# A change to a kernel

A Trainium2 kernel in raw Bass. Each change is traced through the code before it is run; then its result is given, and at the end why.

## The inputs

From the reference program:

~~~python
D_MODEL = 1024
BATCH = 1
SEQ = 256
DEPTH = 2
HEAD_DIM = 64
NA_HEADS = 8
DIFF_HEADS = 4
GQA_Q_HEADS = 8
GQA_KV_HEADS = 2
BRANCH_WIDTH = 512
N_BRANCHES = 3
D_FF = 2816
GRID_W = 64
NA_WIN_ROWS = 8
NA_WIN_COLS = 16
WINDOW = 128
BLOCK = 128
T5_BUCKETS = 32
T5_MAX_DIST = 128
T5_HEADS = DIFF_HEADS + GQA_Q_HEADS
NEG_INF = -1e30
EPS = 1e-6
PROJ_SPLITS = (
    NA_HEADS * HEAD_DIM, NA_HEADS * HEAD_DIM, NA_HEADS * HEAD_DIM,
    DIFF_HEADS * 2 * HEAD_DIM, DIFF_HEADS * 2 * HEAD_DIM, DIFF_HEADS * 2 * HEAD_DIM,
    GQA_Q_HEADS * HEAD_DIM, GQA_KV_HEADS * HEAD_DIM, GQA_KV_HEADS * HEAD_DIM,
)
W_IN_COLS = sum(PROJ_SPLITS)
PROJ_OFFSETS = tuple(sum(PROJ_SPLITS[:i + 1]) for i in range(len(PROJ_SPLITS) - 1))
DEPTH_2 = 1
CTX_LEN = 256
ATTN_HEADS = 8
ATTN_KV_HEADS = 2
GQA_GROUP = ATTN_HEADS // ATTN_KV_HEADS
RET_HEADS = 4
RET_QK_DIM = 64
RET_V_DIM = 128
ATTN_WIDTH = ATTN_HEADS * HEAD_DIM
RET_WIDTH = RET_HEADS * RET_V_DIM
PROJ_DIM = sum(PROJ_SIZES)
def setup_inputs(seed=0):
    out = dict(first_inputs(seed))
    for name, value in second_inputs(seed + 1).items():
        if name != "x":
            out[name + "_2"] = value
    return out
def setup_inputs(seed=0):
    import zlib
    import numpy as np
    out = dict(_drawn_inputs(seed))
    spreads = {}
    factors = {'b_gate': 8.0,
     'na_rpb': 3.671,
     'diff_subln_g': 3.543,
     'gqa_sink': 8.0,
     'b_ada_2': 5.007,
     'norm1_g_2': 3.627,
     'attn_q_norm_2': 8.0,
     'attn_k_norm_2': 8.0,
     'ret_gn_g_2': 5.542,
     'ret_gn_b_2': 8.0,
     'norm2_g_2': 3.077,
     'moe_b_grp_2': 8.0,
     'moe_b_exp_2': 7.673}
    for name, (base, spread) in spreads.items():
        noise = np.random.default_rng([zlib.crc32(name.encode()), seed]).standard_normal(out[name].shape)
        drawn = base * np.exp(spread * noise) if base else spread * noise
        out[name] = jnp.asarray(drawn.astype(out[name].dtype))
    for name, factor in factors.items():
        out[name] = (out[name] * factor).astype(out[name].dtype)
    return out
~~~

## The kernel

This version passes the check below. Parts that the changes do not touch are left out, as marked.

~~~python
import math
from contextlib import ExitStack
import numpy as np
import concourse.bass as bass
from concourse import mybir
ALU = mybir.AluOpType
ACT = mybir.ActivationFunctionType
F32 = mybir.dt.float32
FR = mybir.dt.float32r
U32 = mybir.dt.uint32
I32 = mybir.dt.int32
AX = mybir.AxisListType
P = 128
T = 256
TT = T // P
D = 1024
KD = D // P
# ... lines 18 to 20 left out
HD = 64
# ... lines 22 to 31 left out
BLOCKS = -(-((T * TOP_K + EXPERTS * (SLOTS - 1)) // SLOTS) // QUAD) * QUAD
# ... lines 33 to 35 left out
OFF = 16384.0
ZONE = 4 * (2304 + 22 * 256 + 12 * 256 + 16 * 256 + 3072 + 4608 + 2048 + 1024)
RAW = 6
# ... lines 39 to 45 stand in the diff
for _name, _n in (("ident", P), ("anti", P), ("na_mask", 64), ("rope_cos", T), ("rope_sin", T),
                  ("rope_turn", P), ("head_ones", P), ("distance", 2 * T), ("iota8", 8),
                  ("lam_init", 2), ("ada_sum", 2), ("bucket", 512), ("window", 512)):
# ... lines 49 to 60 left out
def constants():
    c = np.zeros((P, CONST_N + 3 * P), np.float32)
# ... lines 63 to 73 left out
    row, col = (t // 64).astype(np.float32), (t % 64).astype(np.float32)
# ... lines 75 to 178 left out
    for pair in range(BLOCKS // 2):
# ... lines 180 to 197 left out
def build(nc, I, out):
    ctx = ExitStack()
    with ctx:
        def sb(name, shape, dt=F32):
            return ctx.enter_context(nc.sbuf_tensor(name, shape, dt))
        def ev(name):
            return ctx.enter_context(nc.semaphore(name))
        ps = ctx.enter_context(nc.psum_tensor("ps", [P, 8, 512], F32))
        with nc.sbuf_tensor("ring_over", [P, RING_OVER, LONG], F32) as ring_over:
            pass
        W = sb("W", [P, RAW, PIECE])
        WH = sb("WH", [P, PAIRS, PIECE], FR)
# ... lines 210 to 215 stand in the diff
        C = sb("C", [P, CONST_KEPT])
        ones = sb("ones", [P, P])
# ... lines 218 to 223 stand in the diff
        es = sb("es", [P, 4, 2])
        rc = sb("rc", [P, 4, 2])
        sink = sb("sink", [P, 16])
        neglam = sb("neglam", [P, 2])
# ... lines 228 to 233 left out
        lf = sb("lf", [P, 8])
        lf256 = sb("lf256", [P, 8])
        MOD = sb("MOD", [P, 48, 2])
# ... lines 237 to 242 stand in the diff
        lrow = sb("lrow", [1, 40])
        fold = sb("fold", [P, 40])
        LGE = sb("LGE", [P, TT, 40])
# ... lines 246 to 256 left out
        with nc.sbuf_tensor("hl_place", [P, LONG], F32) as hl_place:
            pass
        hl = sb("hl", [P, KD, T], FR)
        def zone(*wanted):
            with ExitStack() as place_of:
                return [place_of.enter_context(nc.sbuf_tensor(*w)) for w in wanted]
        V, QK, yT, gT, Z, T5, S, PT, hh = zone(
            ("V", [P, TT, 1152], F32), ("QK", [P, 22, T], F32), ("yT", [P, 12, T], F32), ("gT", [P, 16, T], F32),
            ("Z", [P, NA_H, 6 * 64], F32), ("T5", [P, 12, 3 * P], F32), ("S", [P, 4, 2 * T], F32),
# ... lines 266 to 269 left out
        mix_h = zone(("mix_h", [P, KD, T], FR))[0]
        mix_l = zone(("up_to_mix_l", [P, TT * 1152 + 22 * T], F32), ("mix_l", [P, KD, T], FR))[1]
        hid_h, hid_l = zone(("hid_h", [P, 2, 2 * T], FR), ("hid_l", [P, 2, 2 * T], FR))
        hT = zone(("gap", [P, ZONE // 4], F32), ("hT", [P, KD, T], F32))[1]
# ... lines 274 to 283 left out
        flat = lambda a: a.rearrange("p a b -> p (a b)")
# ... lines 285 to 295 left out
        cT = gT[:, 8:16, :]
        _, QK_r, yT_r = zone(("before_QK", [P, TT * 1152], F32), ("QK_r", [P, 22, T], FR), ("yT_r", [P, 12, T], FR))
        y_high = (*(yT_r[:, k, :] for k in range(4)), *(QK_r[:, 12 + k, :] for k in range(4)), *(yT_r[:, 8 + k, :] for k in range(4)))
        y_low = (*(QK_r[:, 4 + k, :] for k in range(4)), *(yT_r[:, 4 + k, :] for k in range(4)), *(QK_r[:, 16 + k, :] for k in range(4)))
        nT = flat(T5[:, :, :])[:, 0:2048].rearrange("p (k t) -> p k t", k=KD)
        hc_l = zone(("up_to_yT", [P, TT * 1152 + 22 * T], F32), ("hc_l", [P, KD, T], FR))[1]
        hc_h = zone(("up_to_VR", [P, TT * 1152 + 50 * T + NA_H * 6 * 64 + 2048], F32), ("hc_h", [P, KD, T], FR))[1]
        Dm = gT[:, :, :].rearrange("p (h k) t -> p h k t", h=4)
        VR = flat(T5[:, :, :])[:, 0:2048].rearrange("p (a n) -> p a n", a=4)
        VA = flat(V[:, :, :])[:, 0:512].rearrange("p (a n) -> p a n", a=4)
        raw = flat(Z[:, :, :]).rearrange("p (a n) -> p a n", a=6)
        WG = PT[:, 0, :].rearrange("p (k n) -> p k n", k=KD)
        tmpD = flat(mT[:, :, :])[:, 0:512]
# ... lines 309 to 316 left out
            return vec[:, VEC[name][0] + k:VEC[name][0] + k + 1]
        def cols(name):
            at, n = VEC[name]
# ... lines 320 to 326 stand in the diff
        t5_rep = nc.dram_tensor("t5_rep", (12, P, 512), F32, kind="Internal").ap()
        def load_na(queue, l):
            for half in range(2):
                first = l * NA_H * NA_SHIFTS * NA_ROW + (1 - half) * P + NA_SHIFTS - 1
                for h in range(NA_H):
                    src = bass.AP(tensor=na_rep.tensor, offset=first + h * NA_SHIFTS * NA_ROW,
# ... lines 333 to 335 left out
        mod_scr = nc.dram_tensor("mod_scr", (D,), F32, kind="Internal").ap()
        gate_scr = nc.dram_tensor("gate_scr", (D,), F32, kind="Internal").ap()
# ... lines 338 to 342 left out
        raw_loaded = [ev(f"raw_loaded{i}") for i in range(RAW)]
# ... lines 344 to 354 left out
        work_ready = ev("work_ready")
# ... lines 356 to 362 left out
        smax = ev("row_max_ready")
# ... lines 364 to 374 left out
        merge_free = ev("branch_product_read")
# ... lines 376 to 379 left out
        gate_ready = ev("tanh_ready")
        yn_ready = ev("diff_norm_ready")
        m_ready = ev("merged_ready")
        mix_high = ev("merged_high_ready")
        mix_low = ev("merged_low_ready")
# ... lines 385 to 410 left out
        ring_loaded = [ev(f"ring_loaded{i}") for i in range(RING)]
# ... lines 412 to 416 left out
        wg_ready = ev("router_scaled")
        lrow_ready = ev("logit_bias_row")
# ... lines 419 to 425 stand in the diff
        route_e = ev("route_exp")
        route = ev("route_ready")
# ... lines 428 to 452 left out
        def piece_place(i):
            if i < moe_at:
                return W[:, i % RAW, :], raw_loaded[i % RAW], 16 * (i // RAW + 1)
            n = (i - moe_at) % RING
            if n < RING_OVER:
                tile = ring_over[:, n, :]
# ... lines 459 to 465 stand in the diff
                return False
            return n < used + free or (n < used + ahead and split_at[n] - RAW < split_at[max(used - 3, 0)])
# ... lines 468 to 470 left out
        def piece_source(kind, key, c, half):
# ... lines 472 to 479 left out
            elif kind in ("moe_gate", "moe_up"):
                w = I["moe_w_gate_2" if kind == "moe_gate" else "moe_w_up_2"][0, bass.ds(key, 1)]
                return w.rearrange("o (p k) n -> p (o k) n", k=KD)[:, 4 * c:4 * c + 4, :]
            elif kind == "moe_down":
                w = I["moe_w_down_2"][0, bass.ds(key, 1)]
# ... lines 485 to 490 left out
        def _(sp):
# ... lines 492 to 495 left out
            def spread(dst, src, n):
                row = bass.AP(tensor=src.tensor, offset=0, ap=[[0, P], [1, n]])
                sp.dma_start(dst, row).then_inc(loads, 16)
# ... lines 499 to 526 left out
            def first_experts(pieces):
                for n in pieces:
                    if n == RING_RAW:
                        sp.wait_ge(pair_used, len(split_at))
                    if n == RING_OVER:
# ... lines 532 to 543 stand in the diff
                    kind, e, c, half = plan[moe_at + n]
# ... lines 545 to 556 stand in the diff
                            load_ada(u)
                    if kind == "w_o" and half == 0 and c % 2 == 0:
                        load_ada(first_ada(key, 1) + c // 2)
# ... lines 560 to 562 left out
                    back = i - (RING if i >= moe_at else RAW)
# ... lines 564 to 573 left out
                    if plan[i] == ("w_in2", 0, CHUNK[ORDER[0]], 0):
                        sp.dma_start(moe_const[:, :], I["consts"][:, CONST_MOE:]).then_inc(moe_load, 16)
                        sp.wait_ge(m_ready, KD * DEPTH)
                        sp.dma_start(mod_scr.rearrange("(k p) -> p k", p=P), MOD[:, 24:32, 0], allow_slow_non_contiguous=True)\
# ... lines 578 to 588 left out
            def repeat_rows(scratch, rows, n):
                return bass.AP(tensor=scratch.tensor, offset=0, ap=[[n, rows.shape[0]], [0, rows.shape[1]], [1, n]])
            def load_t5():
                sp.wait_ge(repeated, 32)
                sp.wait_ge(setup, 2)
                src = bass.AP(tensor=t5_rep.tensor, offset=P - 1, ap=[[511, P], [P * 512, 12], [1, 3 * P]])
                sp.dma_start(T5[:, :, :], src).then_inc(t5_load, 16)
            stream(0, RAW)
# ... lines 597 to 600 left out
            stream(RAW, STORE_AT)
# ... lines 602 to 608 left out
            load_t5()
            stream(T5_AT, NA_AT)
            load_na(sp, 0)
# ... lines 612 to 624 stand in the diff
            for j in (0, 2, 1, 3):
                tt, q = j // 2, j % 2
                if tt == 0:
# ... lines 628 to 634 left out
        def _(pe):
# ... lines 636 to 826 left out
            for l in range(DEPTH):
# ... lines 828 to 855 left out
                def scores(s):
                    branch = s // 8
# ... lines 858 to 871 left out
                def head_values(u):
                    branch, i = u // 8, u % 8
                    if i <= 1:
                        dve_did(proj[{0: 5, 1: 11, 2: 14}[branch]])
                    pe.wait_ge(pt_ready, 20 * l + (u + 1 if branch == 0 else 8 + i // 2 + 1 if branch == 1 else u - 3))
# ... lines 877 to 889 left out
                for s in range(MIX_STEPS):
# ... lines 891 to 909 left out
                    if j is not None:
                        branch, i = j // 8, j % 8
                        if i == 0:
                            if branch == 1:
                                pe.wait_ge(yn_ready, due(yn_ready, 4))
                            else:
                                pe.wait_ge(pv_free, 12 * l + 4 * (branch + 1))
# ... lines 917 to 920 left out
                        if j >= 2:
                            pe.wait_ge(merge_free, 24 * l + j - 1)
# ... lines 923 to 949 left out
                    if s == NORM_SPREAD:
                        pe.wait_ge(dn_factor, l + 1)
                        pe.wait_ge(pv_free, 12 * l + 9)
                        pe.wait_ge(merge_free, 24 * l + 8)
# ... lines 954 to 958 left out
                for c in range(4):
                    for half in range(2):
                        w = take("w_o")
                        for f in range(2):
                            for j in range(4):
                                k = 4 * half + j
                                if c == 0 and f == 0:
                                    pe.wait_ge(mix_low, due(mix_low))
# ... lines 967 to 973 left out
            def product(ws, bank, g, half):
# ... lines 975 to 977 left out
                for j in range(4):
# ... lines 979 to 986 left out
                    if g in (2, 3, 7, 8, 9, 10):
                        n, v0 = (P, T) if g in (2, 3) else (256, 0)
                        for tt in range(TT):
                            part = [a[:, k, tt * P:(tt + 1) * P] for a in src]
# ... lines 991 to 1197 left out
            def turn_selection(pair):
                pe.wait_ge(selw_ready, pair // 2 + 1)
# ... lines 1200 to 1282 left out
        def _(act):
# ... lines 1284 to 1289 left out
            def halves(free=0, ahead=PAIRS - 1):
                while may_split(st["split"], st["used"], free, ahead):
                    n = st["split"]
                    i = split_at[n]
                    act.wait_ge(raw_loaded[i % RAW], 16 * (i // RAW + 1))
# ... lines 1295 to 1297 left out
                    nc.scalar.activation(high, W[:, i % RAW, :], ACT.Copy).then_inc(high_ready, 1)
# ... lines 1299 to 1302 left out
            def round_and_square(gain, early=False, mixed=False):
                for b in range(4):
                    act.wait_ge(x_tiles, due(x_tiles))
                    for k in (2 * b, 2 * b + 1):
                        nc.scalar.activation(hh[:, k, :], xT[:, k, :], ACT.Copy, scale=gain(k)).then_inc(norm_h, 1)
# ... lines 1308 to 1318 left out
            def strips_out():
                act.wait_ge(sum_ready, due(sum_ready))
                nc.scalar.activation(rs[:, :], ps[:, 0, 0:T], ACT.Copy).then_inc(part_ready, 1)
# ... lines 1322 to 1325 left out
            def split_to(n):
                while st["split"] < n:
                    i = split_at[st["split"]]
                    act.wait_ge(raw_loaded[i % RAW], 16 * (i // RAW + 1))
                    high, _, before = split_place(st["split"])
                    act.wait_ge(pair_used, before + 1)
                    nc.scalar.activation(high, W[:, i % RAW, :], ACT.Copy).then_inc(high_ready, 1)
                    st["split"] += 1
            def context_root():
                act.wait_ge(cload, 16)
                for tt in range(TT):
                    nc.scalar.activation(cT[:, 4 * tt:4 * tt + 4, :], ctok[:, tt, :].rearrange("p (a n) -> p a n", a=4),
                                         ACT.Square, accum_out=es[:, 0, tt:tt + 1]).then_inc(ctx_sums, 1)
# ... lines 1339 to 1423 left out
            for l in range(DEPTH):
# ... lines 1425 to 1435 left out
                for s in range(MIX_STEPS):
                    j = merged_tile(s)
                    used((s < 24) + (j is not None and j % 2 == 0))
                    if s < 24:
                        b = s % 4
                        act.wait_ge(smax, due(smax))
                        if s >= 16:
                            h = s - 16
                            for q in range(TT):
                                nc.scalar.activation(es[:, b, q:q + 1], sink[:, l * 8 + h:l * 8 + h + 1], ACT.Exp,
                                                     bias=nm[:, b, q:q + 1])
                        for q in range(TT):
                            ins = nc.scalar.activation(S[:, b, q * T:(q + 1) * T], S[:, b, q * T:(q + 1) * T], ACT.Exp,
                                                       bias=nm[:, b, q:q + 1], accum_out=sm[:, b, q:q + 1])
                        ins.then_inc(exps, 1)
                        if s % 2 == 1:
                            act.wait_ge(gate_scaled, due(gate_scaled))
                            for f in range(2):
                                t = s - 1 + f
                                g = gT[:, (t // 8 % 2) * 8 + t % 8, :]
                                ins = nc.scalar.activation(g, g, ACT.Tanh, bias=bgh[:, l * 24 + t:l * 24 + t + 1],
                                                           scale=0.5)
                            ins.then_inc(gate_ready, 1)
                    if s == NORM_SUMS:
                        act.wait_ge(pv_free, 12 * l + 8)
                        nc.scalar.activation(QK[:, 0:4, :], yT[:, 4:8, :], ACT.Square).then_inc(sq_ready, 1)
                    if turned_head(s) is not None:
                        act.wait_ge(turned, due(turned))
                        nc.scalar.activation(PT[:, turned_head(s) % 2, :], ps[:, TURN_BANK, :], ACT.Copy)\
                            .then_inc(pt_ready, 1)
                    if s == NORM_SUMS:
                        act.wait_ge(dn_sums, due(dn_sums))
                        nc.scalar.activation(QK[:, 8, :], ps[:, PV_BANK, 0:T], ACT.Sqrt, bias=eps[:, :],
# ... lines 1469 to 1475 stand in the diff
            block_squares()
            split_to(in2_at + 4)
# ... lines 1478 to 1480 left out
            def square(piece):
                n = 512 if piece in (0, 1) else 256
                evac_wait(idx[piece])
                nc.scalar.activation(S[:, piece % 2, 0:n], raw[:, piece, 0:n], ACT.Square).then_inc(sq_ready, 1)
            def side(kind, piece):
                if kind == "ss":
                    n = 512 if piece in (0, 1) else 256
                    bank = look()
                    nc.scalar.activation(PT[:, piece % 2, 0:n], bank[:, 0:n], ACT.Sqrt, bias=eps[:, :],
                                                 scale=1.0 / HD).then_inc(rms, 1)
                turns.step()
            def decay(h):
# ... lines 1493 to 1495 left out
                nc.scalar.activation(ctxd, dist, ACT.Exp, bias=lf256[:, h:h + 1], scale=lf[:, h:h + 1])
                nc.scalar.activation(tmpD.rearrange("p (a t) -> p a t", a=2), dist, ACT.Exp,
                                     bias=lf256[:, 4 + h:5 + h], scale=dect[:, 4 + h:5 + h])
                nc.scalar.activation(own, own, ACT.Exp).then_inc(dexp, 1)
            for p, g in enumerate(ORDER):
                if g >= 11:
                    bank = look()
                    nc.scalar.activation(S[:, TANH_AT[g], :], bank[:, 0:512], ACT.Tanh, scale=0.5)\
                        .then_inc(gate_ready, 1)
# ... lines 1505 to 1517 left out
            for s in range(19):
                if s < 16:
                    b = s % 4
                    act.wait_ge(smax, due(smax))
                    nc.scalar.activation(S[:, b, :], ps[:, 2 + s % 2, :], ACT.Exp, bias=nm[:, b, 0:1],
                                         accum_out=sm[:, b, 0:1]).then_inc(exps, 1)
                    turns.step()
                if 0 <= s - 1 < 16:
                    b = (s - 1) % 4
                    act.wait_ge(rc_ready, due(rc_ready))
                    nc.scalar.activation(S[:, b, :], S[:, b, :], ACT.Copy, scale=rc[:, b, 0:1]).then_inc(p_ready, 1)
# ... lines 1529 to 1534 left out
            for j in range(2):
                act.wait_ge(work_free, turns.n - 1 + j)
                nc.scalar.activation(mT[:, 4 + 2 * j:6 + 2 * j, :], mT[:, 2 * j:2 * j + 2, :], ACT.Square).then_inc(sq_ready, 1)
            bank = look()
            nc.scalar.activation(S[:, 0, 0:T], bank[:, 0:T], ACT.Sqrt, bias=eps[:, :], scale=1.0 / P).then_inc(rms, 1)
            turns.step(5)
            def scaled_x(k):
                nc.scalar.activation(hT[:, k, :], xT[:, k, :], ACT.Copy, scale=G1[:, 2, k:k + 1]).then_inc(h_ready, 1)
# ... lines 1543 to 1550 left out
            nc.scalar.activation(rs[:, :], ps[:, WORK + (turns.n + 3) % WORK, 0:T], ACT.Copy).then_inc(part_ready, 1)
# ... lines 1552 to 1554 left out
            nc.scalar.activation(rstd_of[:, :], ps[:, 1, 0:TT], ACT.Sqrt, bias=eps[:, :],
                                 scale=1.0 / (32 * D)).then_inc(rms, 1)
            act.wait_ge(rtok_ready, 1)
            for j in range(4):
                bank = look()
                nc.scalar.activation(by_part(h2h, j), bank.rearrange("p (m k) -> p k m", k=KD), ACT.Copy,
                                     scale=rtok[:, j // 2:j // 2 + 1]).then_inc(norm_h, 1)
# ... lines 1562 to 1585 left out
            for half in range(2):
                for tt in (1, 0):
                    act.wait_ge(rows_ready, 2 * half + 2 - tt)
                    nc.scalar.activation(sgE[:, :], ps[:, 2 * tt + half, :], ACT.Square,
                                         accum_out=sm[:, 2 * half + tt, 0:1]).then_inc(row_squares, 1)
# ... lines 1591 to 1595 left out
            for q in range(2):
                act.wait_ge(gained, q + 1)
                nc.scalar.activation(otok[:, 1, q * 512:(q + 1) * 512], otok[:, 1, q * 512:(q + 1) * 512], ACT.Copy,
                                     scale=lamt[:, 1:2]).then_inc(otile_act, 1)
        @block.vector
        def _(dve):
# ... lines 1602 to 1608 left out
            def give(ins):
                ins.then_inc(work_free, 1)
                return turns.step()
            def given():
                dve.wait_ge(work_free, turns.n)
            def link(ins):
                ins.then_inc(order, 1)
                dve.wait_ge(order, due(order))
            def rests(free=0, ahead=PAIRS - 1):
                while may_split(st["split"], st["used"], free, ahead):
# ... lines 1619 to 1627 left out
                    v.tensor_tensor(low, W[:, i % RAW, :], high.bitcast(F32), ALU.subtract).then_inc(low_ready, 1)
# ... lines 1629 to 1632 left out
            def low(k, gain):
                dve.wait_ge(norm_h, due(norm_h))
                v.scalar_tensor_tensor(out=hl[:, k, :], in0=xT[:, k, :], scalar=gain(k), in1=hh[:, k, :].bitcast(F32),
                                       op0=ALU.mult, op1=ALU.subtract).then_inc(h_ready, 1)
            def update(b, scale):
                dve.wait_ge(acc_ready, due(acc_ready))
                x2 = flat(xT[:, 2 * b:2 * b + 2, :])
                v.scalar_tensor_tensor(out=x2, in0=ps[:, b, :], scalar=scale, in1=x2,
                                       op0=ALU.mult, op1=ALU.add).then_inc(x_tiles, 1)
            def update_and_split(scale, gain):
                update(0, scale)
                update(1, scale)
                low(0, gain)
                low(1, gain)
                update(2, scale)
                low(2, gain)
                low(3, gain)
                update(3, scale)
                for k in range(4, KD):
                    low(k, gain)
            def update_mixed(scale, gain):
                for b in range(4):
                    update(b, scale)
                    low(2 * b, gain)
                    low(2 * b + 1, gain)
                    if b < 2:
                        used(2, ahead=0)
                    if b == 2:
# ... lines 1661 to 1668 stand in the diff
                dve.wait_ge(rstd_ready, due(rstd_ready))
            def by_two(a):
                return a.rearrange("p (a t) -> p a t", a=2)
            def factor_by_two():
                return rstd[:, :].rearrange("p (a t) -> p a t", a=1).to_broadcast([P, 2, T])
            def split_to(n):
                while st["split"] < n:
# ... lines 1676 to 1678 left out
                    v.tensor_tensor(low, W[:, i % RAW, :], high.bitcast(F32), ALU.subtract).then_inc(low_ready, 1)
                    st["split"] += 1
            def gains():
                given()
                for i, (a, which, of) in enumerate(((8, 0, "norm1"), (8, 1, "norm1"), (32, 0, "norm2"))):
                    ins = v.scalar_tensor_tensor(out=G1[:, i, :], in0=MOD[:, a:a + 8, which], scalar=1.0, in1=cols(of),
# ... lines 1685 to 1687 left out
            def scale_context():
                dve.wait_ge(ctx_root, 1)
                link(v.reciprocal(rc[:, 0, :], rc[:, 0, :]))
                for tt in range(TT):
                    v.tensor_scalar(ctok[:, tt, :], ctok[:, tt, :], rc[:, 0, tt:tt + 1], None, ALU.mult)\
                        .then_inc(ctx_scaled, 1)
            def modulate_context():
                gains()
                for b in range(5):
# ... lines 1697 to 1703 left out
                    if b:
                        dve.wait_ge(ctx_high, b)
                        v.tensor_tensor(hc_l[:, 2 * b - 2:2 * b, :], cT[:, 2 * b - 2:2 * b, :],
                                        hc_h[:, 2 * b - 2:2 * b, :].bitcast(F32), ALU.subtract).then_inc(ctx_low, 1)
# ... lines 1708 to 1737 left out
            def residual(scale, waited=False):
# ... lines 1739 to 1778 left out
            def late_vectors():
# ... lines 1780 to 1783 left out
                for l in range(DEPTH):
                    scale = 1.0 - (0.8 - 0.6 * math.exp(-0.3 * l))
# ... lines 1786 to 1818 left out
            def ffn(l, i):
                for b in range(FF_BLOCKS):
# ... lines 1821 to 1836 left out
                    v.tensor_tensor(hid_l[:, b % 2, :], hid_f[:, b % 2, :], hid_h[:, b % 2, :].bitcast(F32),
                                    ALU.subtract).then_inc(hid_ready, 1)
# ... lines 1839 to 1852 left out
                    if (l, i, b) == (1, 1, CONTEXT_AT + 2):
                        bank = take()
                        give(v.tensor_tensor(LB[:, :], bank[:, 0:40], rb[:, :], ALU.add))
# ... lines 1856 to 1859 left out
                    ada_columns(ada_unit(l, i, FF_BLOCKS - 1))
                used(2, ahead=PAIRS - 2)
# ... lines 1862 to 1867 stand in the diff
            v.memset(sc_[:, :, :], 0.0)
            bank = take()
            give(v.tensor_copy(vec[:, 0:48], bank[:, 0:48]))
            given()
            for b in range(4):
                bank = take()
                give(v.tensor_copy(flat(xT[:, 2 * b:2 * b + 2, :]), bank))
# ... lines 1875 to 1880 left out
            for l in range(DEPTH):
# ... lines 1882 to 1885 left out
                for c in range(15):
# ... lines 1887 to 1897 left out
                    if c in (4, 5, 10, 11):
# ... lines 1899 to 1902 left out
                        give(ins)
                    elif c == 14:
# ... lines 1905 to 1910 left out
                        give(ins)
                    else:
                        tile = {0: 0, 1: 2, 2: 4, 3: 6, 6: 8, 7: 10, 8: 12, 9: 14, 12: 16, 13: 18}[c]
                        scale = HD ** -0.5 if c in (0, 1, 6, 7, 12, 13) else 1.0
                        give(v.scalar_tensor_tensor(out=QK[:, tile:tile + 2, :], in0=by_two(bank), scalar=scale,
                                                    in1=factor_by_two(), op0=ALU.mult, op1=ALU.mult))
                for s in range(MIX_STEPS):
                    if s < 24:
                        branch, i, b = s // 8, s % 8, s % 4
                        dve.wait_ge(qk_first, due(qk_first))
                        bank = ps[:, QK_BANK + s % 2, :]
                        table_b = Z[:, i, :] if branch == 0 else T5[:, i // 2 if branch == 1 else 4 + i, :]
                        v.tensor_tensor(S[:, b, 0:T], bank[:, 0:T], table_b[:, P:3 * P], ALU.add)
# ... lines 1924 to 1949 stand in the diff
                                if i:
                                    mixed_low(i - 1)
# ... lines 1952 to 1954 left out
                    if u is not None:
                        dve.wait_ge(pv_ready, due(pv_ready))
                        if u // 8 == 1:
                            v.tensor_copy(yT[:, u // 2, :], ps[:, PV_BANK, 0:T]).then_inc(pv_free, 1)
                        else:
                            link(v.tensor_copy(y_high[u // 2], ps[:, PV_BANK, 0:T]))
                            v.tensor_tensor(y_low[u // 2], ps[:, PV_BANK, 0:T], y_high[u // 2].bitcast(F32), ALU.subtract)\
# ... lines 1962 to 1965 left out
                    if s == NORM_SPREAD:
                        for h in range(4):
                            dve.wait_ge(dn_spread, due(dn_spread))
                            ins = v.scalar_tensor_tensor(out=yT[:, 4 + h, :], in0=yT[:, 4 + h, :],
                                                         scalar=subg[:, l:l + 1], in1=ps[:, SPREAD_BANKS[h], 0:T],
# ... lines 1971 to 1980 stand in the diff
                        if s % 2 == 1:
                            dve.wait_ge(gate_done, due(gate_done))
                            v.tensor_tensor(gT[:, (branch % 2) * 8 + i - 1:(branch % 2) * 8 + i + 1, :],
                                            by_two(ps[:, (l * 12 + s // 2) % 2, :]), factor_by_two(), ALU.mult)\
# ... lines 1985 to 1994 stand in the diff
                                ins = v.scalar_tensor_tensor(out=part, in0=part, scalar=rc[:, b, q:q + 1],
# ... lines 1996 to 2009 stand in the diff
                ffn(l, 1)
                if l + 1 < DEPTH:
# ... lines 2012 to 2020 left out
            def side(kind, piece):
                n = 512 if piece in (0, 1, 4, 5) else 256
                r = raw[:, piece, 0:n]
                if kind == "ss":
# ... lines 2025 to 2027 left out
                    give(v.reciprocal(rr, rr))
# ... lines 2029 to 2060 left out
            for p, g in enumerate(ORDER):
# ... lines 2062 to 2076 left out
                else:
                    dve.wait_ge(gate_ready, due(gate_ready))
# ... lines 2079 to 2092 left out
            for s in range(19):
                if s < 16:
# ... lines 2095 to 2097 left out
                    v.tensor_scalar(nm[:, b, 0:1], mx[:, b, 0:1], -1.0, None, ALU.mult).then_inc(smax, 1)
# ... lines 2099 to 2105 left out
                if 0 <= s - 1 < 16:
                    b = (s - 1) % 4
                    dve.wait_ge(exps, due(exps))
                    v.reciprocal(rc[:, b, 0:1], sm[:, b, 0:1]).then_inc(rc_ready, 1)
# ... lines 2110 to 2120 left out
            for j in range(2):
                v.tensor_copy(flat(mT[:, 2 * j:2 * j + 2, :]), ps[:, j, :]).then_inc(gn_ready, 1)
# ... lines 2123 to 2204 left out
            v.tensor_tensor(args[:, :, 4:5], best[:, 1, :, 1:2], best[:, 1, :, 0:1], ALU.subtract).then_inc(route_a, 1)
# ... lines 2206 to 2237 left out
            def block_table():
# ... lines 2239 to 2259 left out
                row, far_row = rows[:, 0:BLOCKS], rows[:, BLOCKS:2 * BLOCKS]
                table_e = yS[0:1, 0:BLOCKS // 2 * n].rearrange("p (b e) -> p b e", e=n)
                for at in (0, BLOCKS // 2):
                    part = slice(at, at + BLOCKS // 2)
# ... lines 2264 to 2354 left out
            def experts(first, last):
# ... lines 2356 to 2362 left out
                for pair in range(first // 2, last // 2):
                    more = pair + 1 < last // 2
                    if more and pair % 2 == 1:
                        select(pair // 2 + 1)
                        select_weighted(pair // 2 + 1)
# ... lines 2368 to 2375 left out
                    give(v.tensor_copy(flat(hidT[:, :, :]), bank))
                    if pair == first // 2:
                        selection_turned(pair)
                    if pair == 0:
                        move_tokens()
                    if more and pair % 2 == 1:
                        gathered(pair // 2 + 1)
                    if more:
# ... lines 2384 to 2393 stand in the diff
                experts(COMMON, BLOCKS)
            dve.wait_ge(final_load, 16)
# ... lines 2396 to 2400 left out
            v.tensor_tensor(rstd_of[:, :], sm[:, 0:2, 0], sm[:, 2:4, 0], ALU.add).then_inc(square_sums, 1)
# ... lines 2402 to 2409 left out
        def _(pool):
            for l in range(DEPTH):
                pool.wait_ge(low_ready, pool_first[l])
                for n in range(pool_first[l], pool_last[l] + 1):
                    pool.wait_ge(high_ready, n + 1)
                    high, low, _ = split_place(n)
                    nc.gpsimd.tensor_tensor(low, W[:, split_at[n] % RAW, :], high.bitcast(F32), ALU.subtract)\
# ... lines 2417 to 2437 left out
~~~

## The check

Each version is built for the chip and then run in the instruction-level simulator with its race detector on. The run must end, and the outputs must be finite and agree with the reference within bounds. A version can fail by a data race, a semaphore race, a deadlock, NaN or inf, wrong values, a read of memory that it has not written, or a refusal by the build. The simulator fills memory that was never written with NaN and refuses most reads of bytes that still belong to an earlier tile. The race detector takes semaphore waits and drains, with what follows from them, as order. Queue order serves between TensorE's matmuls and transposes, except in the row-tile case below; on another engine it does not order a compute instruction's write after an earlier compute instruction's read, whatever the distance. It also counts as data races, when nothing orders them, two engines on one PSUM bank and 32-partition quadrant, reads included; two matmuls from different row tiles of one tiling mode into one bank and quadrant; and two Pool instructions in which different Q7 cores both read or both write the same 16 partitions, the cores being counted from each operand's start partition. A wait on an engine's compute instruction covers its earlier compute instructions. Most reads of SBUF or PSUM bytes last written under another tensor's name are refused, padding included.

## Change 1, to the kernel above

~~~diff
--- before.py
+++ after.py
@@ -39,7 +39,7 @@
 PAIRS = 4
 PIECE = 1024
 LONG = 2 * PIECE
-RING, RING_OVER, RING_ZONE, RING_RAW = 17, 7, 6, RAW // 2
+RING, RING_OVER, RING_ZONE, RING_RAW = 18, 7, 6, RAW // 2
 WORK = 4
 CONST = {}
 _at = 0
@@ -210,6 +210,8 @@
         WL = sb("WL", [P, PAIRS, PIECE], FR)
         xT = sb("xT", [P, KD, T])
         mT = sb("mT", [P, KD, T])
+        with nc.sbuf_tensor("gates_a", [P, 512], F32) as gates_a:
+            pass
         rs = sb("rs", [P, T])
         rstd = sb("rstd", [P, T])
         rstd_of = sb("rstd_of", [P, TT])
@@ -218,6 +220,7 @@
         vec = sb("vec", [P, 256])
         eps = sb("eps", [P, 1])
         eps_sq = sb("eps_sq", [P, 1])
+        zeros = sb("zeros", [P, TT])
         nm = sb("nm", [P, 4, 2])
         mx = sb("mx", [P, 4, 2])
         sm = sb("sm", [P, 4, 2])
@@ -237,6 +240,9 @@
         sc_ = sb("sc_", [P, 8, 32])
         G1 = sb("G1", [P, 3, 8])
         qg = sb("qg", [P, 1])
+        with nc.sbuf_tensor("gates_b", [P, 512], F32) as gates_b:
+            pass
+        gates_of = (gates_a, gates_b)
         WR = sb("WR", [P, KD, 40])
         rb = sb("rb", [P, 40])
         LB = sb("LB", [P, 40])
@@ -320,7 +326,6 @@
             return vec[:, at:at + n]
         ident, anti = const("ident"), const("anti")
         final_rows = C[:, P:P + D]
-        gate_rows = flat(xT[:, 0:4, :])
         na_scr = nc.dram_tensor("na_scr", (DEPTH * NA_H * NA_ROWS, P), F32, kind="Internal").ap()
         t5_scr = nc.dram_tensor("t5_scr", (12, 512), F32, kind="Internal").ap()
         na_rep = nc.dram_tensor("na_rep", (DEPTH * NA_H, NA_SHIFTS, NA_ROW), F32, kind="Internal").ap()
@@ -419,7 +424,7 @@
         shift_scr = ev("shift_written")
         shift_load = ev("shift_load")
         gate_scr_written = ev("gate_written")
-        gate_load = ev("gate_rows_load")
+        gate_load = [ev(f"gate_rows_load{i}") for i in range(2)]
         x_in_rows = ev("x_in_rows")
         selw_ready = ev("weighted_selection_ready")
         route_a = ev("route_arg")
@@ -459,7 +464,8 @@
             elif n < RING_OVER + RING_ZONE:
                 tile = ring_zone[:, n - RING_OVER, :]
             else:
-                tile = (hl_place[:, :], flat(mT[:, :, :]), flat(hT[:, :, :]), turned_place[:, :])[n - RING_OVER - RING_ZONE]
+                tile = (hl_place[:, :], flat(mT[:, :, :]), flat(hT[:, :, :]), turned_place[:, :],
+                        flat(xT[:, :, :]))[n - RING_OVER - RING_ZONE]
             return tile, ring_loaded[n], 16 * ((i - moe_at) // RING + 1)
         def may_split(n, used, free=0, ahead=PAIRS - 1):
             if n >= len(split_at):
@@ -532,12 +538,12 @@
                         sp.wait_ge(m_ready, 2 * KD + 4)
                         row = bass.AP(tensor=I["final_norm_g_2"].tensor, offset=0, ap=[[0, P], [1, D]])
                         sp.dma_start(final_rows, row).then_inc(final_load, 16)
-                        sp.dma_start(gate_scr.rearrange("(k p) -> p k", p=P), MOD[:, 40:48, 0], allow_slow_non_contiguous=True)\
-                            .then_inc(gate_scr_written, 16)
                     if n == RING_OVER + RING_ZONE - 1:
                         sp.wait_ge(lg_ready, 2)
-                    if n == RING - 2:
+                    if n == RING - 3:
                         sp.wait_ge(x_turned, 1)
+                    if n == RING - 1:
+                        sp.wait_ge(x_in_rows, 1)
                     if n < RING_RAW:
                         last = max(moe_at - RAW + (slot - moe_at) % RAW for slot in (2 * n, 2 * n + 1))
                         sp.wait_ge(plain_used, plain_no[last] + 1)
@@ -545,12 +551,17 @@
                     src = piece_source(kind, e, c, half)
                     tile, loaded, _ = piece_place(moe_at + n)
                     sp.dma_start(tile.rearrange("p (k n) -> p k n", k=src.shape[1]), src).then_inc(loaded, 16)
+            def load_gates(half):
+                row = bass.AP(tensor=gate_scr.tensor, offset=half * 512, ap=[[0, P], [1, 512]])
+                sp.dma_start(gates_of[half][:, :], row).then_inc(gate_load[half], 16)
             def stream(first, last):
                 expert = {}
                 for i in range(first, last):
                     kind, key, c, half = plan[i]
                     if plan[i] == ("w_out2", 0, OUT_ORDER[1][2], 1):
                         first_experts((*range(RING_RAW, RING_OVER), RING_OVER + RING_ZONE))
+                        sp.dma_start(gate_scr.rearrange("(k p) -> p k", p=P), MOD[:, 40:48, 0], allow_slow_non_contiguous=True)\
+                            .then_inc(gate_scr_written, 16)
                     if kind == "ffn_gate" and half == 0 and ada_unit(*key, c) is not None:
                         u = ada_unit(*key, c)
                         if key[1] == 0 or u > first_ada(*key) + 1:
@@ -612,13 +623,13 @@
             stream(NA_AT, moe_at)
             first_experts(range(RING_OVER, RING_OVER + RING_ZONE - 1))
             first_experts(range(RING_RAW))
-            first_experts((RING - 1, RING_OVER + RING_ZONE - 1, RING - 3, RING - 2))
+            first_experts((RING - 2, RING_OVER + RING_ZONE - 1, RING - 4, RING - 3, RING - 1))
             sp.wait_ge(gate_scr_written, 16)
-            sp.wait_ge(x_in_rows, 1)
-            sp.dma_start(gate_rows, bass.AP(tensor=gate_scr.tensor, offset=0, ap=[[0, P], [1, D]])).then_inc(gate_load, 16)
+            load_gates(0)
             fixed_end = plan.index(("moe_gate", FIXED, 0, 0))
             stream(moe_at + RING, fixed_end)
             sp.wait_ge(table_ready, 1)
+            load_gates(1)
             stream(fixed_end, rest_at)
             with sp.If(sp.value_load(expert_of[0:1, 63:64], min_val=0, max_val=BLOCKS) > COMMON):
                 stream(rest_at, len(plan))
@@ -1469,7 +1480,7 @@
                                              scale=1.0 / P).then_inc(dn_root, 1)
                     if j is not None and j >= 16:
                         act.wait_ge(m_ready, due(m_ready))
-                        nc.scalar.activation(mix_h[:, j - 16, :], mT[:, j - 16, :], ACT.Copy).then_inc(mix_high, 1)
+                        nc.scalar.activation(mix_h[:, j - 16, :], mT[:, j - 16, :], ACT.Copy, scale=0.5).then_inc(mix_high, 1)
                 used(4, ahead=0)
                 round_and_square(lambda k: col("norm_g", l * 24 + 16 + k), mixed=True)
                 ffn(l, 1)
@@ -1661,8 +1672,8 @@
                         rests(ahead=2)
             def mixed_low(k):
                 dve.wait_ge(mix_high, due(mix_high))
-                v.tensor_tensor(mix_l[:, k, :], mT[:, k, :], mix_h[:, k, :].bitcast(F32), ALU.subtract)\
-                    .then_inc(mix_low, 1)
+                v.scalar_tensor_tensor(out=mix_l[:, k, :], in0=mT[:, k, :], scalar=0.5, in1=mix_h[:, k, :].bitcast(F32),
+                                       op0=ALU.mult, op1=ALU.subtract).then_inc(mix_low, 1)
             def norm_factor():
                 dve.wait_ge(rms, due(rms))
                 v.reciprocal(rstd[:, :], rs[:, :]).then_inc(rstd_ready, 1)
@@ -1862,6 +1873,7 @@
             v.memset(ones[:, :], 1.0).then_inc(setup, 1)
             link(v.memset(padt, 0.0))
             v.memset(eps_sq[:, :], EPS * EPS)
+            link(v.memset(zeros[:, :], 0.0))
             v.memset(eps[:, :], EPS).then_inc(pad_ready, 1)
             v.memset(rb[:, 4:8], -3e38)
             v.memset(WR[:, :, 4:8], 0.0)
@@ -1924,26 +1936,32 @@
                         v.tensor_tensor(S[:, b, T:2 * T], bank[:, T:2 * T], table_b[:, 0:2 * P], ALU.add)\
                             .then_inc(qk_free, 1)
                         dve.wait_ge(qk_free, due(qk_free))
-                        link(v.tensor_reduce(mx[:, b, :], S[:, b, :].rearrange("p (a n) -> p a n", a=2), AX.X, ALU.max))
+                        ins = v.tensor_reduce(nm[:, b, :], S[:, b, :].rearrange("p (a n) -> p a n", a=2), AX.X, ALU.max,
+                                              negate=True)
                         if branch == 2:
-                            v.tensor_scalar(nm[:, b, :], mx[:, b, :], sink[:, l * 8 + i:l * 8 + i + 1], -1.0,
-                                                     ALU.max, ALU.mult).then_inc(smax, 1)
-                        else:
-                            v.tensor_scalar(nm[:, b, :], mx[:, b, :], -1.0, None, ALU.mult).then_inc(smax, 1)
+                            link(ins)
+                            h = l * 8 + i
+                            ins = v.scalar_tensor_tensor(out=nm[:, b, :], in0=sink[:, h:h + 1].to_broadcast([P, TT]),
+                                                         scalar=-1.0, in1=nm[:, b, :], op0=ALU.mult, op1=ALU.min)
+                        ins.then_inc(smax, 1)
                     j = merged_tile(s)
                     used((s < 24) + (j is not None and j % 2 == 0))
                     if j is not None:
                         branch, i = j // 8, j % 8
+                        dve.wait_ge(gate_ready, 12 * l + j // 2 + 1)
                         dve.wait_ge(merge_ready, due(merge_ready))
                         bank = ps[:, MERGE_BANK + j % 2, :]
                         g = gT[:, (branch % 2) * 8 + i, :]
                         if branch == 0:
-                            v.tensor_tensor(mT[:, i, :], bank[:, 0:T], g, ALU.mult).then_inc(merge_free, 1)
+                            v.scalar_tensor_tensor(out=mT[:, i, :], in0=g, scalar=1.0, in1=bank[:, 0:T],
+                                                   op0=ALU.add, op1=ALU.mult).then_inc(merge_free, 1)
                             dve.wait_ge(merge_free, due(merge_free))
                         else:
-                            v.tensor_tensor(rs[:, :], bank[:, 0:T], g, ALU.mult).then_inc(merge_free, 1)
+                            v.scalar_tensor_tensor(out=rs[:, :], in0=g, scalar=1.0, in1=bank[:, 0:T],
+                                                   op0=ALU.add, op1=ALU.mult).then_inc(merge_free, 1)
                             dve.wait_ge(merge_free, due(merge_free))
-                            ins = v.tensor_tensor(mT[:, i, :], mT[:, i, :], rs[:, :], ALU.add)
+                            ins = v.scalar_tensor_tensor(out=mT[:, i, :], in0=rs[:, :], scalar=1.0, in1=mT[:, i, :],
+                                                         op0=ALU.mult, op1=ALU.add)
                             if branch == 2:
                                 ins.then_inc(m_ready, 1)
                                 dve.wait_ge(m_ready, due(m_ready))
@@ -1971,10 +1989,12 @@
                                                          op0=ALU.mult, op1=ALU.mult)
                         link(ins)
                         for h in range(4):
-                            ins = v.tensor_copy(y_high[4 + h], yT[:, 4 + h, :])
+                            ins = v.scalar_tensor_tensor(out=y_high[4 + h], in0=yT[:, 4 + h, :], scalar=1.0,
+                                                         in1=yT[:, 4 + h, :], op0=ALU.mult, op1=ALU.min)
                         link(ins)
                         for h in range(4):
-                            v.tensor_tensor(y_low[4 + h], yT[:, 4 + h, :], y_high[4 + h].bitcast(F32), ALU.subtract)\
+                            v.scalar_tensor_tensor(out=y_low[4 + h], in0=yT[:, 4 + h, :], scalar=1.0,
+                                                   in1=y_high[4 + h].bitcast(F32), op0=ALU.mult, op1=ALU.subtract)\
                                 .then_inc(yn_ready, 1)
                     if s < 24:
                         branch, i, b = s // 8, s % 8, s % 4
@@ -1985,10 +2005,12 @@
                                 .then_inc(gate_scaled, 1)
                         dve.wait_ge(exps, due(exps))
                         if branch == 2:
-                            link(v.tensor_tensor(sm[:, b, :], sm[:, b, :], es[:, b, :], ALU.add))
+                            link(v.scalar_tensor_tensor(out=sm[:, b, :], in0=sm[:, b, :], scalar=1.0, in1=es[:, b, :],
+                                                        op0=ALU.mult, op1=ALU.add))
                         link(v.reciprocal(rc[:, b, :], sm[:, b, :]))
                         if branch == 1 and i % 2 == 1:
-                            link(v.tensor_scalar(rc[:, b, :], rc[:, b, :], neglam[:, l:l + 1], None, ALU.mult))
+                            link(v.scalar_tensor_tensor(out=rc[:, b, :], in0=rc[:, b, :], scalar=neglam[:, l:l + 1],
+                                                        in1=zeros[:, :], op0=ALU.mult, op1=ALU.add))
                         for q in range(TT):
                             part = S[:, b, q * T:(q + 1) * T]
                             if branch == 1 and i % 2 == 1:
@@ -1996,14 +2018,12 @@
                                                              in1=S[:, b - 1, q * T:(q + 1) * T],
                                                              op0=ALU.mult, op1=ALU.add)
                             else:
-                                ins = v.tensor_scalar(part, part, rc[:, b, q:q + 1], None, ALU.mult)
+                                ins = v.scalar_tensor_tensor(out=part, in0=part, scalar=rc[:, b, q:q + 1], in1=part,
+                                                             op0=ALU.mult, op1=ALU.min)
                         ins.then_inc(p_ready, 1)
                         if branch == 1 and i % 2 == 0:
                             dve.wait_ge(p_ready, l * 24 + s + 1)
-                        if s % 2 == 1:
-                            dve.wait_ge(gate_ready, due(gate_ready))
-                            g = flat(gT[:, (branch % 2) * 8 + i - 1:(branch % 2) * 8 + i + 1, :])
-                            link(v.tensor_scalar(g, g, 0.5, 0.5, ALU.mult, ALU.add))
+                due(gate_ready, 12)
                 mixed_low(KD - 1)
                 used(4, ahead=0)
                 update_mixed(1.0, lambda k: col("norm_g", l * 24 + 16 + k))
@@ -2384,10 +2404,9 @@
                         selection_turned(pair + 1)
                     for half in range(2):
                         bank = take()
-                        if pair == 0 and half == 0:
-                            dve.wait_ge(gate_load, 16)
-                        give(v.tensor_tensor(yS[:, half * 512:(half + 1) * 512], bank,
-                                             gate_rows[:, half * 512:(half + 1) * 512], ALU.mult))
+                        if pair == 0:
+                            dve.wait_ge(gate_load[half], 16)
+                        give(v.tensor_tensor(yS[:, half * 512:(half + 1) * 512], bank, gates_of[half][:, :], ALU.mult))
             dve.wait_ge(shift_load, 16)
             experts(0, COMMON)
             with dve.If(dve.value_load(expert_of[0:1, 63:64], min_val=0, max_val=BLOCKS) > COMMON):
~~~

### Trace

1. The hunks, in order:
 - RING goes from 17 to 18.
 - `gates_a` is placed and released before `rs`. `zeros` is new. `gates_b` is placed and released before `WR`.
 - `gate_rows` in `xT` goes away. `gate_load` becomes two semaphores.
 - `piece_place` gains `flat(xT)` as slot 17.
 - `first_experts` loses the gate store and shifts its index tests. The store moves to the `w_out2` point of `stream`. `load_gates` is issued twice.
 - `mix_h` and `mix_l` take scale 0.5.
 - DVE clears `zeros`.
 - The maximum is negated in the reduce, and the sink is folded in with a min.
 - Merges use (g+1) and wait on `gate_ready`. The halving pass goes.
 - Several DVE ops become `scalar_tensor_tensor`.
 - `yS` reads `gates_of`.

2. Slots. Slots 0–6 are ring_over, 7–12 zone, 13 hl_place, 14 mT, 15 hT, 16 turned_place, 17 xT. The calls load 3..6 and 13, then 7..11, then 0..2, then (16, 12, 14, 15, 17). Every slot from 0 to 17 is loaded exactly once. `n == RING - 3` is 15, so `x_turned` still guards hT. The width of xT is 8*256 = 2048 = LONG. `ring_loaded` has range(RING) entries. The numbering closes.

3. Is xT free when slot 17 lands? `if n == RING - 1: sp.wait_ge(x_in_rows, 1)` precedes the load. The old code overwrote only xT[:, 0:4] behind the same wait; the new one takes all eight k. The increment of `x_in_rows` is left out, so whether 1 covers both halves cannot be read. The name and the single use suggest one increment on the last copy. The other xT readers come earlier: `scaled_x` fills hT, whose turning is waited for by `x_turned`, and the squares feed the router norm, whose sums PE makes before the last increment of `lg_ready` (2, at n = 12). A residual doubt stays on the omitted line.

4. What lies under gates_a? It is 512*4 = 2048 bytes, and `rs` and `rstd` take 1024 each, so it covers just those two. `load_gates(0)` follows n = 12 with `sp.wait_ge(lg_ready, 2)`, and also `x_in_rows`. The last printed `rs` write is ACT's `part_ready` copy, which leads through PE to `rstd_of`, `rtok` and the scaled h2h. PE reads `rs` before the last increment of `lg_ready`, so `rs` is dead by then as far as printed. Later lines use `rstd_of`, `rtok` and `sm`, not `rs` or `rstd`. It closes on `lg_ready`.

5. What lies under gates_b? WR takes 8*40*4 = 1280 bytes. rb, LB, lrow and fold take 160 each, making 1920. The remaining 128 bytes are the start of LGE. `load_gates(1)` follows `sp.wait_ge(table_ready, 1)`. The block table is built from the routing choices, which are made from LGE after WR, rb and LB were used. The omitted routing lines are not printed past this, but nothing printed reads these tensors after the table.

6. Can the second load come too late? SP runs `stream(moe_at + RING, fixed_end)` first, and DVE waits at pair 0, half 1 on `gate_load[1]`. If a piece in that stream needed a slot freed only after pair 0's `yS`, the two would wait for ever. A moe_gate or moe_up piece spans 4 of 8 k rows, which suggests six pieces per block. With four fixed blocks, the last piece is 23, which reuses slot 5, a pair 0 slot. PE frees that in pair 0's products, before DVE's wait: `bank = take()` stands first. FIXED is left out; with six or more it could close a cycle. The pairs are grouped in quads, so four is plausible. As for `table_ready`, `table_e = yS[...]` shows that the table uses yS as scratch, so it is built before yS results are written. The wait closes subject to FIXED.

7. The gate store. It reads MOD[:, 40:48] earlier than before. It comes right after `first_experts((*range(RING_RAW, RING_OVER), ...))`, whose n = 3 waits `pair_used` for all split pieces. The split pieces run into the second block's projection (`split_to(in2_at + 4)`), some of whose operands DVE makes after the last `ada_columns` in `ffn(1, 1)`. So the MOD columns are written. The load waits `gate_scr_written` 16, as a DMA dependency needs by the Trainium skill's DMA page.

8. Halving. The gate was 0.5*tanh + 0.5. Now mT sums (tanh + 1)*bank, `mix_h` is 0.5*mT rounded and `mix_l` is 0.5*mT − mix_h. The factor is whole and linear, and both halves carry it. No other printed mixing reader of mT exists. Each stt has one PSUM input, in1, which is legal by the skill's PSUM page.

9. The gate wait. ACT increments `gate_ready` once per odd s, so tiles t = 0, 1 give 1 and tiles 22, 23 give 12. DVE waits 12*l + j//2 + 1: j = 0 gives 1, j = 11 gives 6, j = 23 gives 12, and layer 1 starts at 13. `due(gate_ready, 12)` after the loop moves the counter for the later `due` users. Branch 2 rewrites gT[0:8] at s = 17 and on. The branch 0 merges that read it were followed by `dve.wait_ge(merge_free, ...)`, so the write after read is ordered. ACT's tanh follows `gate_scaled`. No deadlock appears, since the old code waited for the same increments at each odd s.

10. Maximum. nm = −max; in branch 2, min(−sink, −max) = −max(sink, max). `link(ins)` stands between the reduce and the in-place stt, and `smax` is on the last one. ACT's read of nm[b] four steps back is covered by DVE's `exps` wait of that step. The broadcast of a [P, 1] column has the form that `factor_by_two` uses.

11. Does min(part*rc, part) equal part*rc? It needs rc ≤ 1, with part ≥ 0. The row maximum contributes exp(0), so sm is at least 1 up to the table's error. In branch 2 the sink term gives that 1 when the sink is the maximum. Holds. The odd diff heads, with a negative rc, take the other path. y_high is min(y, y) rounded to FR, the same as the copy.

12. `zeros`: `link(v.memset(zeros...))` waits at once on `order`, long before `in1=zeros[:, :]`. rc*neglam + 0 is right. It is eight bytes per partition, and the gates tensors add no kept space.

13. Forecast: the arithmetic and the waits close on the printed lines. The riskiest new access is the DMA into all of xT as slot 17, closed by `sp.wait_ge(x_in_rows, 1)`. Next come the reuse of LGE's first bytes after `table_ready` and the place of `load_gates(1)` behind the fixed stream. A failure would most likely be a race or a hang there. A pass is the likelier result.

Verdict before the run: it passes the check (chance of passing: 73 in 100).

### Result

The version passed the check. It also gave the right result on a Trainium2 chip.

## Why change 1 passed

A near version failed with a data race:

~~~text
RaceCondition: Single-core race (core 0)
WRITE(S) without proper synchronization with prior op WRITE(S) which is DVE instruction #1504, but this WRITE is only synchronized with DVE instructions through #1503.
Prior Instruction I-22211 : DVE TensorScalarPtr wait:S[tanh_ready]>=1 out=[dt.float32@S_set+1536:[[2048, 128], [1, 512]]] in=[dt.float32@S_set+1536:[[2048, 128], [1, 512]], 0.5, 0.5] op0=AluOpType.mult reverse0=False op1=AluOpType.add reverse1=False apply_transpose=False is_tensor_scalar_addr=False is_scalar_tensor_tensor=False is_tensor_tensor_scan=False negate_second_output=False  update:S[dve_order]++1
[cut]
~~~

From that version to this one:

~~~diff
--- before.py
+++ after.py
@@ -2024,4 +2024,5 @@
                         if branch == 1 and i % 2 == 0:
                             dve.wait_ge(p_ready, l * 24 + s + 1)
+                due(gate_ready, 12)
                 mixed_low(KD - 1)
                 used(4, ahead=0)
~~~

The place where the near version broke was the bookkeeping of `gate_ready`. The old loop called `dve.wait_ge(gate_ready, due(gate_ready))` at each odd step: 12 times a layer, 24 over `DEPTH = 2`. The merges now wait on explicit values, `12 * l + j // 2 + 1`, which do not advance the counter behind `due`. The line `due(gate_ready, 12)` advances it, so the first wait in the later `for p, g in enumerate(ORDER):` loop asks for 25.

The near version lacks only that line. Its message shows the result: I-22211 carries `wait:S[tanh_ready]>=1`, a value that layer 0's first tanh already meets. It rewrites `S` at element 1536, which is slot 3, with 0.5 and 0.5. ACT's `nc.scalar.activation(S[:, TANH_AT[g], :], ...)` likely is the other WRITE; the message does not print it. The message says that this other WRITE is synchronized only with DVE instructions through #1503, one short of #1504.

The deciding rule comes from the code and the message: a semaphore wait orders its engine only after the increments that its value counts, so a value that earlier increments already meet orders nothing newer.

The merges themselves stay ordered, with values 1 to 12 in layer 0 and from 13 in layer 1.

The trace in hindsight. The forecast was right. Step 9 decided it: it saw that `due(gate_ready, 12)` "moves the counter for the later `due` users". It did not recount the later value, 25, and step 13 ranked xT as riskiest instead.

Step 8 is false in "Each stt has one PSUM input": the `mixed_low` and `mT` sum forms have none, so the count is at most one. Step 10 also likens two broadcasts too loosely: `factor_by_two` repeats a middle axis of a three-axis view, while `sink[:, h:h + 1]` repeats its last axis, and only the `to_broadcast` call is shared.

Step 3 rested on the left-out increment of `x_in_rows`, step 5 on left-out routing lines, step 6 on guesses at FIXED and six pieces per block, and step 7 on left-out contents of `split_at`. The pass settles these doubts for the simulator, and the chip run gave right values.

To carry over. When waits written with a running counter are replaced by waits on explicit values, recount what later users of that counter will ask for and check that something still advances it.
